# A change to a kernel

A Trainium2 kernel in raw Bass. Each change is traced through the code before it is run; then its result is given, and at the end why.

## The inputs

From the reference program:

~~~python
D_MODEL = 1024
BATCH = 1
SEQ = 256
DEPTH = 2
N_MIXERS = 2
NORM_EPS = 1e-6
GDN_K_HEADS = 8
GDN_V_HEADS = 16
GDN_HEAD_K = 128
GDN_HEAD_V = 128
GDN_CONV = 4
GDN_CHUNK = 64
GDN_QK = GDN_K_HEADS * GDN_HEAD_K
GDN_V = GDN_V_HEADS * GDN_HEAD_V
GDN_CONV_DIM = 2 * GDN_QK + GDN_V
GDN_PROJ = GDN_CONV_DIM + GDN_V + 2 * GDN_V_HEADS
SC_WIDTH = 2 * D_MODEL
SC_CONV = 3
SC_PROJ = 4 * SC_WIDTH
N_GDN_LAYERS = (DEPTH + 1) // 2
N_SC_LAYERS = DEPTH // 2
DEPTH_2 = 1
RET_HEADS = D_MODEL // 256
RET_QK_DIM = D_MODEL
RET_V_DIM = 2 * D_MODEL
RET_HEAD_QK = RET_QK_DIM // RET_HEADS
RET_HEAD_V = RET_V_DIM // RET_HEADS
RET_CHUNK = 128
ROPE_BASE = 10000.0
GN_EPS = 1e-5
CONV_DIM = D_MODEL
CONV_WIDTH = 31
LN_EPS = 1e-5
RMS_EPS = 1e-6
IN_SPLITS = (RET_QK_DIM, RET_QK_DIM, RET_V_DIM, RET_V_DIM, CONV_DIM, CONV_DIM, CONV_DIM, D_MODEL, D_MODEL)
IN_WIDTH = sum(IN_SPLITS)
_drawn_inputs = setup_inputs
def setup_inputs(seed=0):
    out = dict(first_inputs(seed))
    for name, value in second_inputs(seed + 1).items():
        if name != "x":
            out[name + "_2"] = value
    return out
def setup_inputs(seed=0):
    import zlib
    import numpy as np
    out = dict(_drawn_inputs(seed))
    spreads = {}
    factors = {'b_ada_2': 4.65,
     'pre_norm_g_2': 8.0,
     'conv_b_2': 23.637,
     'conv_ln_g_2': 8.0,
     'conv_ln_b_2': 42.948,
     'post_norm_g_2': 8.0}
    for name, (base, spread) in spreads.items():
        noise = np.random.default_rng([zlib.crc32(name.encode()), seed]).standard_normal(out[name].shape)
        drawn = base * np.exp(spread * noise) if base else spread * noise
        out[name] = __import__('jax').numpy.asarray(drawn.astype(out[name].dtype))
    for name, factor in factors.items():
        out[name] = (out[name] * factor).astype(out[name].dtype)
    return out
~~~

## The kernel

This version passes the check below. Parts that the changes do not touch are left out, as marked.

~~~python
import math
from contextlib import ExitStack
import numpy as np
import concourse.bass as bass
from concourse import mybir
F32 = mybir.dt.float32
F32R = mybir.dt.float32r
I32 = mybir.dt.int32
ACT = mybir.ActivationFunctionType
ALU = mybir.AluOpType
AX_X = mybir.AxisListType.X
P = 128
SEQ = 256
NT = SEQ // P
# ... lines 15 to 20 left out
VH, KH = 16, 8
HD = 128
GQK, GV = KH * HD, VH * HD
# ... lines 24 to 30 left out
HG = 4
NPAIR = VH // HG
# ... lines 33 to 69 left out
G_ROW = 32
def build(nc, x_in, pre_norm_w, post_norm_w, gdn_w_in, gdn_conv_w, gdn_A_log, gdn_dt_bias, gdn_norm_w, gdn_w_out,
# ... lines 72 to 74 left out
    with ctx:
        def sem(name):
            return ctx.enter_context(nc.semaphore(name))
# ... lines 78 to 80 left out
        def at(name, offset, shape, dt=F32):
            return nc.alloc_sbuf_tensor_at(name, shape, dt, offset=offset)
# ... lines 83 to 92 left out
        K = 1024
# ... lines 94 to 97 left out
        x = new("x", [P, NT, D])
        o_hT, o_yT, o_ada, o_ar = room(16 * K), room(32 * K), room(8 * K), room(64 * K)
        hT = at("hT", o_hT, [P, 2, KT, SEQ], F32R)
        hT_hi, hT_lo = hT[:, 0, :, :], hT[:, 1, :, :]
        yT_hi, yT_lo = at("yT_hi", o_yT, [P, 2 * KT, SEQ], F32R), at("yT_lo", o_yT + 16 * K, [P, 2 * KT, SEQ], F32R)
        ada = [at(f"ada{s}", o_ar + (44 + 4 * s) * K, [P, D]) for s in range(ADA)]
        ada_sum = at("ada_sum", o_ar + 32 * K, [P, ADA, D])
        const = new("const", [P, C_LOW + 1, P])
        ident, ones = const[:, C_ID, :], const[:, C_ONE, :]
        o_row = room(4 * K)
        row = at("row", o_row, [P, D])
        nw_col = new("nw_col", [P, 1])
        par = new("par", [P, 4, P])
        bg = new("bg", [P, SEQ])
        bgt = new("bgt", [P, NT, P])
        eg = new("eg", [P, NT, VH])
        nbeg = new("nbeg", [P, NT, VH])
        wdec = new("wdec", [P, VH])
        lnss, rk, epsq = (at(n, o_ada + 6 * K + 64 * s, [P, NT, KH]) for s, n in enumerate(("lnss", "rk", "epsq")))
        ngk, nb = (at(n, o_ada + 6 * K + 256 + 128 * s, [P, NT, VH]) for s, n in enumerate(("ngk", "nb")))
        acols = new("acols", [P, 4])
        mod = new("mod", [P, 3 * KT])
        gain1, gain2 = new("gain1", [P, 2 * KT]), new("gain2", [P, KT])
        eps_r, eps_n = new("eps_r", [P, 1]), new("eps_n", [P, 1])
        warm = new("warm", [P, 3])
        ss, ms, part, rstd, yss = new("ss", [P, 4]), new("ms", [P, 4]), new("part", [P, 4]), new("rstd", [P, 4]), new("yss", [P, NT, D // CW2])
        o_ss, o_rs = new("o_ss", [P, NT, VH]), new("o_rs", [P, NT, VH])
        freq = new("freq", [P, 1])
        gst, gmv, grs, gnm = new("gst", [P, NT, 6]), new("gmv", [P, NT, 2]), new("grs", [P, NT]), new("gnm", [P, NT])
        xn = at("xn", o_ar, [P, NT, D])
        hx = at("hx", o_ar + 8 * K, [P, KT, SEQ])
        junk = at("junk", o_ar + 8 * K, [P, NT, D])
# ... lines 130 to 135 stand in the diff
        ba_raw = at("ba_raw", o_ar + 32 * K, [P, KT, P])
        ba_hi = at("ba_hi", o_ar + 36 * K, [P, KT, P], F32R)
        ba_lo = at("ba_lo", o_ar + 40 * K, [P, KT, P], F32R)
        gz, gl, gs = (at(f"gate{s}", o_ar + (44 + s) * K, [P, SEQ]) for s in range(3))
        LT = at("LT", o_yT, [P, NT, VH, P])
        Lq = at("Lq", o_yT + 16 * K, [P, BS * BS])
        Tq = at("Tq", o_yT + 20 * K, [P, BS * BS])
        outer = at("outer", o_ada + 7 * K, [P, BS // 2 * BS // 2])
        Tc = at("Tc", o_yT + 24 * K, [P, NT * VH, 2 * BS])
        S1 = at("S1", o_raw + 16 * K, [P, VH, P])
        S = [qkvT[:, 0:VH, 0:P], S1[:, :, :]]
        E = at("E", o_ada, [P, NT, HG, P])
        nbT = at("nbT", o_ada + 4 * K, [NT * VH, P])
        nbq = at("nbq", o_ada + 4 * K + 512, [P, BS])
        keep = at("keep", o_ada + 5 * K, [P, P])
        Z5 = [at(f"Z5{q}", o_ada + 512 * q, [P, HG, BS]) for q in range(2)]
        Z6 = [at(f"Z6{q}", o_ada + (1 + q) * K, [P, HG, 2 * BS]) for q in range(2)]
        ktok = at("ktok", o_row, [P, KH, HD])
        kdec, R, U, V, s1 = (at(n, o_hT + 2 * s * K, [P, HG, P]) for s, n in enumerate(("kdec", "R", "U", "V", "s1")))
        qS = [at(f"qS{q}", o_hT + (10 + 2 * q) * K, [P, HG, P]) for q in range(2)]
        osq = [at("osq0", o_hT + 14 * K, [P, HG, P]), at("osq1", o_ada + 4 * K, [P, HG, P])]
        sc_u = at("sc_u", o_ar + 16 * K, [P, 2, SEQ])
        sc_cu = at("sc_cu", o_ar + 18 * K, [P, 2, SEQ])
        sc_v = at("sc_v", o_ar + 20 * K, [P, 2, SEQ])
        sc_y = at("sc_y", o_ar + 22 * K, [P, 2, SEQ])
        sc_z = at("sc_z", o_ar + 24 * K, [P, 2, SEQ])
        sc_yz = at("sc_yz", o_ar + 26 * K, [P, 2, SEQ])
        sc_cb = at("sc_cb", o_ar + 4 * K, [P, 2, SEQ])
        sc_zs = at("sc_zs", o_ar + 6 * K, [P, 2, SEQ])
        sc_part = at("sc_part", o_ar, [P, 2, 2, SEQ])
        mod_t = at("mod_t", o_ar + 16 * K, [P, D])
        mod_p = at("mod_p", o_ar + 20 * K, [P, 3 * KT, P // BS])
        fold = at("fold", o_ar + 21 * K, [P, BS])
        aP = at("aP", o_ar, [P, KT, CPAD + SEQ])
        cv = at("cv", o_ar + 9728, [P, KT, SEQ])
        o_q = o_ar + 9728 + 8 * K
# ... lines 172 to 177 left out
        cT_hi, cT_lo = at("cT_hi", o_ar, [P, KT, SEQ], F32R), at("cT_lo", o_q + 24 * K, [P, KT, SEQ], F32R)
# ... lines 179 to 185 left out
        pos_i = at("pos_i", o_ar + 28 * K, [P, SEQ], I32)
        ang, turn = at("ang", o_ar + 29 * K, [P, SEQ]), at("turn", o_ar + 30 * K, [P, 2, SEQ])
# ... lines 188 to 190 left out
        def bank(b, inner=SEQ):
            return psum[:, b, :].rearrange("p (a n) -> p a n", n=inner)
        raw_ready = [sem(f"raw_ready{s}") for s in range(RING)]
        hi_ready, lo_ready = sem("hi_ready"), sem("lo_ready")
        half_done = sem("half_done")
        bank_free = sem("bank_free")
        ada_ready = [sem(f"ada_ready{s}") for s in range(ADA)]
        ada_used = sem("ada_used")
        x_loaded = [sem(f"x_loaded{t}") for t in range(NT)]
        vecs_loaded, small_loaded, ba_loaded, rope_loaded = (
            sem(n) for n in ("vecs_loaded", "small_loaded", "ba_loaded", "rope_loaded"))
        row_loaded, decay_loaded, cleared, padded = (
            sem(n) for n in ("row_loaded", "decay_loaded", "cleared", "padded"))
        small_turned, small_ready = sem("small_turned"), sem("small_ready")
        pre_ss, pre_rstd, xn_ready = sem("pre_ss"), sem("pre_rstd"), sem("xn_ready")
        turned, hx_ready, hhi_ready, h_ready = (
            sem(n) for n in ("turned", "hx_ready", "hhi_ready", "h_ready"))
        y_ready, post_rstd = sem("y_ready"), sem("post_rstd")
        x_ready = sem("x_ready")
        out_done = sem("out_done")
        y_squared, first_done = sem("y_squared"), sem("first_done")
        post_std, pre_std, ln_rstd, o_std, gn_std = (
            sem(n) for n in ("post_std", "pre_std", "ln_rstd", "o_std", "gn_std"))
        taps_loaded = sem("taps_loaded")
        ident_loaded, gain_loaded = sem("ident_loaded"), sem("gain_loaded")
        lnss_ready, ngk_ready, nb_ready = sem("lnss_ready"), sem("ngk_ready"), sem("nb_ready")
        nbT_ready, blocks_out, turned_out, solve_loaded = (
            sem(n) for n in ("nbT_ready", "blocks_out", "turned_out", "solve_loaded"))
        tap0, tap_step, qkv_ready = sem("tap0"), sem("tap_step"), sem("qkv_ready")
        ba_hi_ready, ba_lo_ready, ba_done = sem("ba_hi_ready"), sem("ba_lo_ready"), sem("ba_done")
        beta_ready, gate_v, gate_a, g_ready = (
            sem(n) for n in ("beta_ready", "gate_v", "gate_a", "g_ready"))
        bg_turned, bgt_ready, eg_ready = sem("bg_turned"), sem("bgt_ready"), sem("eg_ready")
# ... lines 224 to 231 stand in the diff
        w5_done, z5_ready, t5_done, t5_ready = (
            sem(n) for n in ("w5_done", "z5_ready", "t5_done", "t5_ready"))
        w6_done, z6_ready, s6_done, s6_ready = (
            sem(n) for n in ("w6_done", "z6_ready", "s6_done", "s6_ready"))
        kdec_ready, u_done, u_ready, o0_done, s1_done, s1_ready = (
            sem(n) for n in ("kdec_ready", "u_done", "u_ready", "o0_done", "s1_done", "s1_ready"))
        ks_done, r_ready, qs_ready, vn_done, vn_ready, o1_done = (
            sem(n) for n in ("ks_done", "r_ready", "qs_ready", "vn_done", "vn_ready", "o1_done"))
        oa_ready, ob_ready, osqa_ready, osqb_ready, o_var = (
            sem(n) for n in ("oa_ready", "ob_ready", "osqa_ready", "osqb_ready", "o_var"))
        o_rstd, og_ready = sem("o_rstd"), sem("og_ready")
        yT_turned, yhi_ready, y_op_ready = sem("yT_turned"), sem("yhi_ready"), sem("y_op_ready")
        sc_cu_ready, sc_act, sc_step = sem("sc_cu_ready"), sem("sc_act"), sem("sc_step")
        mod_done, mod_ready, gain2_ready = sem("mod_done"), sem("mod_ready"), sem("gain2_ready")
        glu_ready, ang_step, ang_ready, trig_ready = (
            sem(n) for n in ("glu_ready", "ang_step", "ang_ready", "trig_ready"))
        rp_step = sem("rp_step")
        sco_done, st_ready, ro_done, gn_step, gn_ready = (
            sem(n) for n in ("sco_done", "st_ready", "ro_done", "gn_step", "gn_ready"))
        rg_ready = sem("rg_ready")
        ln_sum_step = sem("ln_sum_step")
        cv_step, mean_done, xc_ready, a2_ready, var_done, ln_step = (
            sem(n) for n in ("cv_step", "mean_done", "xc_ready", "a2_ready", "var_done", "ln_step"))
        lna_ready, lns_ready, lnz_ready = sem("lna_ready"), sem("lns_ready"), sem("lnz_ready")
        chi_ready, cop_ready, mg_ready, mhi_ready, mop_ready = (
            sem(n) for n in ("chi_ready", "cop_ready", "mg_ready", "mhi_ready", "mop_ready"))
        qs_done, o1_ready, gn_rec, ln_mean = (
            sem(n) for n in ("qs_done", "o1_ready", "gn_rec", "ln_mean"))
        gate_diag, gate_row, row_mul = sem("gate_diag"), sem("gate_row"), sem("row_mul")
        block = ctx.enter_context(nc.Block())
        step_b = BS * P + BS
        step_h = NB * step_b
        l_dram = nc.dram_tensor("l_scratch", (NT * VH * step_h,), F32, kind="Internal").ap()
# ... lines 265 to 270 stand in the diff
            return w[:, :, :].rearrange("p k n -> p (k n)").rearrange("p (k n) -> p k n", n=CW2)
        def loop(eng, n, step):
            if n == 1:
                step(0)
            else:
                with eng.Fori(0, n) as i:
                    step(i)
        def heads(ap, n):
            return ap.rearrange("p (a n) -> p a n", a=1).to_broadcast([P, n, ap.shape[-1]])
        def twos(ap):
            return ap.rearrange("p (n r) -> p n r", r=2)
        def over(ap, rows, n):
            return ap.rearrange("p (a n) -> p a n", n=1).to_broadcast([rows, ap.shape[-1], n])
        @block.sync
        def _(sp):
            def cols(w, r0, c, n=CC):
                return w[r0:r0 + D, bass.ds(c, n)].rearrange("(k p) n -> p k n", p=P)
            def wide_cols(w, r0, c):
                return w[r0:r0 + KH2 * P, bass.ds(c, CW2)].rearrange("(k p) n -> p k n", p=P)
            def chunk(g, slot, src, wait=True):
                if wait:
                    sp.wait_ge(lo_ready, g * 2 - 2 * (RING - 1))
                o = raw[slot][:, :, :] if src.shape[-1] == CC else wide(raw[slot])
                sp.dma_start(o, src).then_inc(raw_ready[slot], 16)
            def phase(name, where, with_ada=False, start=0, of=cols):
                g0 = FIRST[name]
                def step(i):
                    for j in range(4):
                        w, r0, c = where(i, j)
                        g = i * 4 + (g0 + j)
                        chunk(g, j, of(w, r0, c))
                        if with_ada and j < ADA:
# ... lines 303 to 320 left out
            sp.dma_start(vecs[:, 0, :], gdn_conv_w[0].rearrange("j (n p) -> (j n) p", p=P)).then_inc(taps_loaded, 16)
            def qkv_cols(c):
                return cols(gdn_w_in[0], 0, QKV[c] * CC)
            chunk(0, 0, qkv_cols(0), wait=False)
            chunk(1, 1, qkv_cols(1), wait=False)
            chunk(2, 2, qkv_cols(2), wait=False)
            ba0 = GQKV + GV
            sp.wait_ge(padded, 1)
            sp.dma_start(ba_raw[:, :, 0:VH], cols(gdn_w_in[0], 0, ba0, VH)).then_inc(ba_loaded, 16)
            sp.dma_start(ba_raw[:, :, G_ROW:G_ROW + VH], cols(gdn_w_in[0], 0, ba0 + VH, VH)).then_inc(ba_loaded, 16)
            chunk(3, 3, qkv_cols(3), wait=False)
            for at_row, v in ((V_PRE2, pre_norm_g_2), (V_BADA, b_ada_2), (V_CB, conv_b_2),
                              (V_LG, conv_ln_g_2), (V_LB, conv_ln_b_2), (V_C, c_2)):
                n = v.shape[0] * v.shape[1] // P
                sp.dma_start(vecs[at_row:at_row + n, 1, :], v.rearrange("l (k p) -> (l k) p", p=P)).then_inc(vecs_loaded, 16)
            sp.dma_start(vecs[V_SC:P, 1, :], sc_conv_w[0].rearrange("j (n p) -> (j n) p", p=P)).then_inc(vecs_loaded, 16)
            sp.dma_start(vecs[:, 2, :], conv_w_2[0, 0:16].rearrange("j (n p) -> (j n) p", p=P)).then_inc(vecs_loaded, 16)
            sp.dma_start(vecs[0:120, 3, :], conv_w_2[0, 16:CW].rearrange("j (n p) -> (j n) p", p=P)).then_inc(vecs_loaded, 16)
            sp.dma_start(acols[G_ROW:G_ROW + VH, 0:1], gdn_A_log.rearrange("l h -> h l")).then_inc(small_loaded, 16)
            sp.dma_start(acols[G_ROW:G_ROW + VH, 1:2], gdn_dt_bias.rearrange("l h -> h l")).then_inc(small_loaded, 16)
            sp.dma_start(freq[:, :], freqs).then_inc(small_loaded, 16)
            sp.dma_start(const[:, 2:C_LOW + 1, :], masks[:, 2:C_LOW + 1, :]).then_inc(small_loaded, 16)
            sp.dma_start(nw_col[:, :], gdn_norm_w.rearrange("l d -> d l")).then_inc(small_loaded, 16)
            def blocks_out_and_in(p):
                for c in range(NT):
                    at_h = (VH * c + HG * p) * step_h
                    sp.wait_ge(lt_ready, NT * p + c + 1)
                    sp.dma_start(scratch(l_dram, at_h, [[P, P], [step_h, HG], [1, P]]), LT[:, c, HG * p:HG * (p + 1), :]).then_inc(blocks_out, 16)
                sp.wait_ge(blocks_out, 16 * NT * (p + 1))
                for c in range(NT):
                    at_h = (VH * c + HG * p) * step_h
                    q0 = (VH * c + HG * p) * NB
# ... lines 353 to 367 stand in the diff
            def blocks_home():
                sp.wait_ge(solve_step, 2 * (BS - 1) + 1)
                sp.dma_start(t_dram, Tq[:, :]).then_inc(blocks_out, 16)
                sp.wait_ge(sq_turned, 1)
                sp.dma_start(s_dram, Lq[:, :]).then_inc(turned_out, 16)
                sp.wait_ge(blocks_out, 16 * (NT * NPAIR + 1))
                sp.wait_ge(filled, T_SIDE)
                for b in range(NB - 1):
# ... lines 376 to 382 stand in the diff
                        rows = slice(b * BS, (b + 1) * BS)
                        sp.dma_start(S[c][rows, :, rows], scratch(s_dram, (c * VH * NB + b) * BS * BS, [[BS, BS], [NB * BS * BS, VH], [1, BS]])).then_inc(s_loaded[c], 16)
            def two_halves(w):
                return lambda i, j: (w, j % 2 * D, i * 512 + j // 2 * CC)
            def two_pieces(w, c0):
                return lambda i, j: (w, j % 2 * (KH2 * P), i * 1024 + (c0 + j // 2 * CW2))
            def four_pieces(w):
                return lambda i, j: (w, j * (KH2 * P), i * CW2)
            for j in (0, 1, 3, 2):
                if j == 3:
                    blocks_home()
                if j == 2:
                    sp.wait_ge(vn_ready, NPAIR)
                chunk(FIRST["gdn_out"] + j, j, wide_cols(gdn_w_out[0], j * (KH2 * P), 0))
            sp.dma_start(row[:, :], post_norm_w[0:1, :].to_broadcast([P, D])).then_inc(row_loaded, 16)
            phase("gdn_out", four_pieces(gdn_w_out[0]), start=1, of=wide_cols)
            sp.wait_ge(y_op_ready, KT)
            phase("sc_in", lambda i, j: (sc_w_in[0], 0, i * CC + (0, 2 * SCW, SCW, 3 * SCW)[j]), with_ada=True)
            sp.wait_ge(x_ready, NT * OUT_PIECES)
            sp.dma_start(row[:, :], post_norm_w[1:2, :].to_broadcast([P, D])).then_inc(row_loaded, 16)
            sp.dma_start(decay[:, :, :], decays).then_inc(decay_loaded, 16)
            sp.dma_start(pos_i[:, :], positions_2.to_broadcast([P, SEQ])).then_inc(rope_loaded, 16)
            phase("sc_out", four_pieces(sc_w_out[0]), of=wide_cols)
            win = w_in_2[0]
            o_k, o_v, o_zr, o_uv, o_ug, o_zc, o_g = 0, 2 * D, 4 * D, 6 * D, 7 * D, 8 * D, 9 * D
            phase("glu", lambda i, j: (win, 0, i * 512 + ((o_uv if j % 2 else o_ug) + j // 2 * CC)))
            sp.wait_ge(x_ready, 2 * NT * OUT_PIECES)
            sp.dma_start(row[:, :], post_norm_g_2[0:1, :].to_broadcast([P, D])).then_inc(row_loaded, 16)
            phase("qk", lambda i, j: (win, 0, i * 1024 + (o_k + j * CC)))
            phase("v", two_pieces(win, o_v), of=wide_cols)
            phase("zret", two_pieces(win, o_zr), of=wide_cols)
            phase("zconv", lambda i, j: (win, 0, o_zc + j * CC))
# ... lines 415 to 426 left out
        def _(pe):
# ... lines 428 to 537 left out
                    for i in range(COUNT[name] // 4):
                        step(i)
                elif loop_beside is not None:
                    n = COUNT[name] // 4
                    with pe.Fori(0, n - KT // 4) as i:
                        step(i)
                    with pe.Fori(0, KT // 4) as i:
                        step(i + (n - KT // 4), i)
                else:
                    loop(pe, COUNT[name] // 4, step)
            def keep_clock(times):
                for _ in range(times):
                    pe.matmul(bank(1, P)[:, 0:C_LOW + 1, :], ident, const[:, 0:C_LOW + 1, :], start=True, stop=True)
            def pre_norm(n, fill=(0, 0)):
                for t in range(NT):
                    keep_clock(fill[t])
                    for k in range(KT):
                        if k % KH2 == 0:
                            pe.wait_ge(xn_ready, (NT * n + t) * 2 + k // KH2 + 1)
                        mm = pe.transpose(bank(4 + k // 2, P)[:, k % 2 * NT + t, :], xn[:, t, k * P:(k + 1) * P], ident)
                        if t == NT - 1 and k % 2:
                            mm.then_inc(turned, 1)
            pe.wait_ge(ident_loaded, 16)
            pe.wait_ge(gain_loaded, 16)
            pe.transpose(psum[:, 7, 0:2 * KT], vecs[0:2 * KT, 1, :], ident[0:2 * KT, 0:2 * KT]).then_inc(small_turned, 1)
            pe.wait_ge(taps_loaded, 16)
            pe.transpose(psum[:, 3, 0:P], vecs[:, 0, :], ident).then_inc(small_turned, 1)
            pre_norm(0)
            def squares(n):
                pe.wait_ge(sq_ready, n + 1)
                for m in range(2):
                    for t in range(NT):
# ... lines 570 to 587 stand in the diff
                if p:
                    pe.wait_ge(pt_ready, n - NT + 1)
                else:
                    pe.wait_ge(lnss_ready, 1)
                qk = qkvT[:, 0:2 * KT, :].rearrange("p (s n) t -> p s n t", s=2)
                for e in range(2):
                    mm = pe.matmul(bank((5, 7)[c])[:, e, :].rearrange("p (s n) -> p s n", s=2), qkvT[:, KT + 2 * p + e, cs], qk[:, :, 2 * p + e, cs],
                                   start=True, stop=True)
                mm.then_inc(kq_ready, 1)
            def beside_qkv(c):
                if 2 <= c < 6:
                    squares(c - 2)
                if c == 2:
                    pe.wait_ge(ba_lo_ready, 1)
                    for k in range(KT):
                        mm = product(psum[:, 6, 0:SEQ], ba_hi[:, k, :], ba_lo[:, k, :], hT_hi[:, k, :], hT_lo[:, k, :], k == 0, k == KT - 1)
                    mm.then_inc(ba_done, 1)
                if c == 3:
                    pe.wait_ge(vecs_loaded, VECS)
                    for n in range(3):
                        r = 120 if n == 2 else P
                        mm = pe.transpose(bank(5, P)[:, n, 0:r], vecs[0:r, n + 1, :], ident[0:r, 0:r])
                    mm.then_inc(small_turned, 1)
                if c == 5:
                    pe.wait_ge(g_ready, NT)
                    for t in range(NT):
                        mm = pe.transpose(bank(6, P)[:, t, :], bg[:, t * P:(t + 1) * P], ident)
# ... lines 615 to 629 stand in the diff
                if c == 0:
                    pe.wait_ge(pt_ready, NT * NPAIR)
                if c < 4:
                    squares(4 + c)
                if c == 0:
                    for n in range(2):
                        for a in range(HG):
                            mm = pe.transpose(bank(5 + n, P)[:, a, :], qkvT[:, KT + HG * n + a, 0:P], ident)
                        mm.then_inc(k_turned, 1)
                if 1 <= c < 5:
                    pe.wait_ge(qkv_ready, COUNT["qkv"])
                    for n in (2 * c - 2, 2 * c - 1):
                        t, q = n // NPAIR, n % NPAIR
                        if n < 2:
                            pe.wait_ge(ktok_ready, n + 1)
                        else:
                            pe.wait_ge(vb_ready, n - 1)
                        for a in range(HG):
                            mm = pe.transpose(bank(5 + n % 2, P)[:, a, :], qkvT[:, 2 * KT + HG * q + a, t * P:(t + 1) * P], ident)
                        mm.then_inc(v_turned, 1)
                if c == Z_AHEAD - 2:
                    pe.wait_ge(vb_ready, 2 * NPAIR - 1)
            wide_phase("z", hT_hi, hT_lo, beside=beside_z, upto=Z_AHEAD)
            def halves_of(e):
                return slice(2 * e * BS, (2 * e + 1) * BS), slice((2 * e + 1) * BS, (2 * e + 2) * BS)
            def level5_w(n):
                p, c = GROUPS[n]
                if n == 0:
                    pe.wait_ge(bank_free, 4 + FIRST["z"] + Z_AHEAD - 1)
                    pe.wait_ge(tc_loaded, 16 * (NB - 1))
                else:
                    pe.wait_ge(z5_ready, n)
                for a in range(HG):
                    h = HG * p + a
                    for e in range(2):
                        lo, hi = halves_of(e)
                        mm = pe.matmul(bank(0, BS)[hi, a, :], LT[lo, c, h, hi], Tc[lo, c * VH + h, 0:BS], start=True, stop=True)
# ... lines 667 to 682 left out
            def level6_w(n):
# ... lines 684 to 687 left out
                for a in range(HG):
                    h = HG * p + a
                    mm = pe.matmul(bank(2, 2 * BS)[lower, a, :], LT[upper, c, h, lower], Tc[upper, c * VH + h, :], start=True, stop=True)
# ... lines 691 to 700 left out
            def apply(p, stage):
# ... lines 702 to 706 left out
                if stage == 1:
                    pe.wait_ge(s6_ready, GROUPS.index((p, 0)) + 1)
                    if p == 0:
                        pe.wait_ge(vb_ready, 2 * NPAIR)
# ... lines 711 to 716 left out
                if stage == 2:
                    pe.wait_ge(u_ready, p + 1)
                    pe.wait_ge(kdec_ready, p + 1)
                    if p == 0:
                        pe.wait_ge(masked, NT * NPAIR)
# ... lines 722 to 738 left out
            def turn_y(q):
                pe.wait_ge(og_ready, q + 1)
                for kp in (2 * q, 2 * q + 1):
                    if kp >= 2:
                        pe.wait_ge(y_op_ready, kp - 1)
                    else:
                        pe.wait_ge(s6_ready, 2 * NPAIR)
                    for k in range(2):
                        for t in range(NT):
                            mm = pe.transpose(bank(2 + kp % 2, P)[:, 2 * k + t, :], zo[:, t, (2 * kp + k) * P:(2 * kp + k + 1) * P], ident)
                    mm.then_inc(yT_turned, 1)
            for r in range(ROUNDS):
# ... lines 751 to 758 left out
                for p in range(NPAIR):
# ... lines 760 to 767 left out
                for p in range(NPAIR):
# ... lines 769 to 817 left out
            def turn_two(c):
                for kp in (2 * c, 2 * c + 1):
# ... lines 820 to 823 left out
                    for k in range(2):
                        for t in range(NT):
                            mm = pe.transpose(bank(4 + kp % 4, P)[:, 2 * k + t, :], vt[:, t, (2 * kp + k) * P:(2 * kp + k + 1) * P], ident)
# ... lines 827 to 849 left out
        def _(act):
# ... lines 851 to 878 left out
            def x_squares(n, t):
                for q in range(2):
# ... lines 881 to 885 left out
                    act.activation(junk[:, t, c], x[:, t, c], ACT.Square, scale=D ** -0.5, accum_out=ss[:, 2 * t + q:2 * t + q + 1]).then_inc(pre_ss, 1)
                act.wait_ge(pre_ss, (NT * n + t) * 2 + 2)
                act.wait_ge(pre_rstd, (NT * n + t) * 2 + 1)
                act.activation(ms[:, t:t + 1], ss[:, 2 * t + 1:2 * t + 2], ACT.Sqrt, bias=part[:, t:t + 1]).then_inc(pre_std, 1)
            def pre_norm(n, gain=None):
# ... lines 891 to 895 left out
                for kp in range(KT // 2):
                    if n < 2:
                        act.wait_ge(turned, KT // 2 * n + kp + 1)
                        for k in range(2):
                            i = act.activation(hT_hi[:, 2 * kp + k, :], bank(4 + kp)[:, k, :], ACT.Copy, scale=gain(2 * kp + k))
# ... lines 901 to 909 left out
            def y_square(n, b, block, t):
                act.wait_ge(y_ready, 4 * n + 2 * block + t + 1)
                return act.activation(junk[:, t, block * CW2:(block + 1) * CW2], psum[:, b + t, :], ACT.Square, scale=D ** -0.5,
                                      accum_out=yss[:, t, block:block + 1])
            def y_root(t):
                act.activation(ms[:, 2 + t:3 + t], yss[:, t, 1:2], ACT.Sqrt, bias=part[:, 2 + t:3 + t]).then_inc(post_std, 1)
            def y_norm(n, name):
                mid, last = COUNT[name] // 2 - 1, COUNT[name] - 1
                b0 = FIRST_BANK.get(name, 0)
                def each(i, j, done):
                    c = 4 * i + j
                    if c == mid:
                        y_square(n, b0, 0, 0)
                        y_square(n, b0, 0, 1).then_inc(bank_free, COUNT[name] // 2)
                    if c == last:
                        b = (b0 + 2) % 4
                        y_square(n, b, 1, 0).then_inc(y_squared, 1)
                        act.wait_ge(y_squared, n + 1)
                        act.wait_ge(post_rstd, 3 * n + 1)
                        y_root(0)
                        if n < 2:
                            x_squares(n + 1, 0)
                        y_square(n, b, 1, 1).then_inc(bank_free, COUNT[name] // 2)
                        act.wait_ge(bank_free, 4 + FIRST[name] + COUNT[name])
                        y_root(1)
                        if n < 2:
                            x_squares(n + 1, 1)
                return each
            def col(v):
                return lambda k: par[:, 1, v + k:v + k + 1]
            act.wait_ge(cleared, 1)
            act.activation(warm[:, 2:3], eps_r[:, :], ACT.Sqrt)
            pre_norm(0, lambda k: gain1[:, k:k + 1])
            act.wait_ge(small_ready, 2)
            gr = slice(G_ROW, G_ROW + VH)
            def exponentials(p):
                if p == 0:
                    act.wait_ge(wd_sub, 1)
                    act.activation(eg[:, :, :], bgt[:, :, gr], ACT.Exp)
                    act.activation(rk[:, :, :], lnss[:, :, :], ACT.Exp, scale=-0.5)
# ... lines 950 to 960 stand in the diff
                    act.activation(E[:, c, :, :], E[:, c, :, :], ACT.Exp, scale=-1.0).then_inc(e_ready, 1)
            def silu(c):
                act.wait_ge(bank_free, 4 + c + 1)
                act.activation(qkvT[:, 2 * QKV[c]:2 * QKV[c] + 2, :], cacc[c % 2][:, :, :], ACT.Silu).then_inc(qkv_ready, 1)
            def squares(n):
                if n < 4:
                    act.wait_ge(qkv_ready, n + 1)
                if n >= 2:
                    act.wait_ge(l2_sum, n - 1)
                act.activation(sq[n % 2][:, :, :], qkvT[:, 2 * QKV[n]:2 * QKV[n] + 2, :], ACT.Square).then_inc(sq_ready, 1)
            act.activation(warm[:, 0:1], eps_r[:, :], ACT.Silu)
            for c in range(COUNT["qkv"]):
                split_hi(0, 0, c + 1, 1)
                if c == 6:
                    act.wait_ge(l2_sum, KT // 2)
                    act.activation(lnss[:, :, :].rearrange("p t n -> p (t n)"), psum[:, 7, 0:NT * KH], ACT.Ln, bias=eps_r[:, :]).then_inc(lnss_ready, 1)
                if c in (8, 10, 12, 14):
                    exponentials((c - 8) // 2)
                split_hi(0, 0, c + 2, 0)
                if c == 11:
                    act.wait_ge(small_turned, 4)
                    act.activation(nbT[:, :], psum[0:NT * VH, 6, 0:P], ACT.Copy).then_inc(nbT_ready, 1)
                act.wait_ge(half_done, 2 * c + 6)
                if c >= 2:
                    act.wait_ge(qkv_ready, c - 1)
                for m in range(2):
                    w = (GCONV - 1) * 32 + 2 * QKV[c] + m
                    a = act.activation(cacc[c % 2][:, m, :], bank(c % 4)[:, m, :], ACT.Copy, scale=par[:, 0, w:w + 1])
                a.then_inc(tap0, 1)
                if c == 1:
                    act.wait_ge(ba_loaded, 32)
# ... lines 992 to 996 left out
                if c == 3:
# ... lines 998 to 1000 left out
                    act.activation(bg[0:VH, :], psum[0:VH, 6, 0:SEQ], ACT.Sigmoid).then_inc(beta_ready, 1)
                    act.activation(acols[gr, 2:3], acols[gr, 0:1], ACT.Exp).then_inc(gate_a, 1)
                    act.wait_ge(gate_v, 2)
                    act.activation(gl[gr, :], gl[gr, :], ACT.Exp, scale=-1.0).then_inc(gate_a, 1)
                    act.wait_ge(gate_a, 2)
                    act.activation(gs[gr, :], gl[gr, :], ACT.Ln, bias=1.0).then_inc(gate_a, 1)
# ... lines 1007 to 1009 left out
            def beside_z(i, j, done):
# ... lines 1011 to 1016 left out
                if 1 <= c < 5:
                    for n in (2 * c - 2, 2 * c - 1):
                        t, q = n // NPAIR, n % NPAIR
                        act.wait_ge(v_turned, n + 1)
                        for a in range(HG):
                            h = HG * q + a
                            v = act.activation(qkvT[:, 2 * KT + h, t * P:(t + 1) * P], bank(5 + n % 2, P)[:, a, :], ACT.Copy, scale=bgt[:, t, h:h + 1])
# ... lines 1024 to 1029 left out
            def level5(n):
# ... lines 1031 to 1033 left out
                act.activation(Tc[BS:2 * BS, c * VH + HG * p:c * VH + HG * (p + 1), 0:BS], bank(1, BS)[BS:2 * BS, 0:HG, :], ACT.Copy)
# ... lines 1035 to 1042 left out
            def apply(p, stage):
# ... lines 1044 to 1054 left out
                if stage == 3:
# ... lines 1056 to 1058 left out
                    for a in range(HG):
                        h = HG * p + a
                        i = act.activation(qS[p % 2][:, a, :], b1[:, a, :], ACT.Copy, scale=eg[:, 1, h:h + 1])
# ... lines 1062 to 1074 left out
            def turn_y(q):
                for kp in (2 * q, 2 * q + 1):
                    act.wait_ge(yT_turned, kp + 1)
                    act.activation(yT_hi[:, 2 * kp:2 * kp + 2, :], bank(2 + kp % 2), ACT.Copy, scale=nw_col[:, :]).then_inc(yhi_ready, 1)
            for r in range(ROUNDS):
# ... lines 1080 to 1082 left out
                for p in range(NPAIR):
                    if r == STAGE1[p] + 7:
                        turn_y(p)
                for p in range(NPAIR):
# ... lines 1087 to 1099 left out
            def sc_each(i, j, done):
                g = FIRST["sc_in"]
                if j == 2:
                    act.wait_ge(sc_cu_ready, i + 1)
                    for m in range(2):
                        w = par[:, 1, bass.ds(i * 2 + (V_SC + (SCONV - 1) * 16 + m), 1)]
                        a = act.activation(sc_v[:, m, :], sc_cu[:, m, :], ACT.Copy, scale=w)
# ... lines 1107 to 1145 left out
            def group_norm(h):
# ... lines 1147 to 1149 left out
                act.activation(grs[:, :], gmv[:, :, 1], ACT.Sqrt, bias=eps_n[:, :]).then_inc(gn_std, 1)
                act.wait_ge(gn_rec, 2 * (h + 1))
                for t in range(NT):
# ... lines 1153 to 1155 left out
                    act.activation(og[t][:, :], psum[:, 4 + n % 4, :], ACT.Identity, scale=grs[:, t:t + 1], bias=gnm[:, t:t + 1]).then_inc(gn_ready, 1)
# ... lines 1157 to 1177 left out
            def layer_norm(i, j, done):
# ... lines 1179 to 1184 left out
                if c == 3:
                    act.wait_ge(var_done, 1)
                    act.activation(lnm[:, 1, :], psum[:, 7, 0:SEQ], ACT.Sqrt, scale=1.0 / D, bias=eps_n[:, :]).then_inc(ln_step, 1)
                if c == 4:
                    for n in range(KT):
                        act.wait_ge(lns_ready, n // 2 + 1)
                        act.activation(cv[:, n, :], cv[:, n, :], ACT.Silu, scale=par[:, 1, V_LG + n:V_LG + n + 1],
                                       bias=par[:, 1, V_LB + n:V_LB + n + 1]).then_inc(lna_ready, 1)
# ... lines 1193 to 1205 left out
        def _(pool):
# ... lines 1207 to 1214 left out
            for n in range(NT * NPAIR):
                p, c = n // NT, n % NT
                mine = PT[:, c, HG * p:HG * (p + 1), :]
                pool.wait_ge(pt_ready, n + 1)
                pool.tensor_tensor(mine, mine, heads(keep[:, :], HG), ALU.mult).then_inc(masked, 1)
# ... lines 1220 to 1228 left out
            for p in range(NPAIR):
# ... lines 1230 to 1256 left out
        def _(dve):
# ... lines 1258 to 1364 left out
            dve.memset(bg[:, :], 0.0).then_inc(cleared, 1)
# ... lines 1366 to 1377 left out
            gr = slice(G_ROW, G_ROW + VH)
# ... lines 1379 to 1395 left out
            def products(p):
                for c in range(NT):
                    n = NT * p + c
                    dve.wait_ge(e_ready, n + 1)
                    dve.wait_ge(kq_ready, n + 1)
                    kq = psum[:, (5, 7)[c], :].rearrange("p (e s n) -> p e s n", e=2, s=2)
                    for s, o, done in ((1, LT, lt_ready), (0, PT, pt_ready)):
                        for e in range(2):
                            two = slice(HG * p + 2 * e, HG * p + 2 * e + 2)
                            i = dve.scalar_tensor_tensor(out=o[:, c, two, :], in0=E[:, c, 2 * e:2 * e + 2, :], scalar=rk[:, c, 2 * p + e:2 * p + e + 1],
                                                         in1=heads(kq[:, e, s, :], 2), op0=ALU.mult, op1=ALU.mult)
                        i.then_inc(done, 1)
            for c in range(COUNT["qkv"]):
                if c == 6:
                    dve.wait_ge(bg_turned, 2)
                    dve.tensor_copy(bgt[:, :, :], bank(6, P)[:, 0:NT, :]).then_inc(bgt_ready, 1)
                    dve.wait_ge(bgt_ready, 1)
                    dve.wait_ge(lnss_ready, 1)
                    for t in range(NT):
                        i = dve.scalar_tensor_tensor(out=twos(ngk[:, t, :]), in0=over(lnss[:, t, :], P, 2), scalar=-0.5,
                                                     in1=twos(bgt[:, t, gr]), op0=ALU.mult, op1=ALU.subtract)
# ... lines 1417 to 1419 left out
                    dve.tensor_tensor(wdec[:, :], psum[:, 6, SEQ:SEQ + VH], ngk[:, 0, :], ALU.add).then_inc(wd_sub, 1)
# ... lines 1421 to 1431 left out
                if c == 4:
# ... lines 1433 to 1437 left out
                    for t in range(NT):
                        cs = slice(t * P, (t + 1) * P)
                        dve.tensor_tensor_scan(bg[gr, cs], const[gr, C_ONE, :], gz[gr, cs], 0.0, ALU.mult, ALU.add).then_inc(g_ready, 1)
# ... lines 1441 to 1444 left out
                if c == 9:
                    dve.wait_ge(eg_ready, 1)
                    for t in range(NT):
                        i = dve.scalar_tensor_tensor(out=twos(nb[:, t, :]), in0=twos(bgt[:, t, 0:VH]), scalar=-1.0,
# ... lines 1449 to 1453 left out
            def solve_op(j, second):
# ... lines 1455 to 1459 left out
                if not second:
                    col = L3[:, j, j + 1:BS].rearrange("p (r c) -> p r c", c=1).to_broadcast([P, n, m])
                    row_j = T3[:, j:j + 1, 0:m].to_broadcast([P, n, m])
# ... lines 1463 to 1471 left out
            def beside_z(i, j, done):
                c = 4 * i + j
                if c == 0:
                    dve.wait_ge(solve_loaded, 16 * (NT * NPAIR + 1))
                    dve.wait_ge(filled, EYE)
                    L3 = Lq[:, :].rearrange("p (j i) -> p j i", i=BS)
                    dve.tensor_tensor(L3, L3, nbq[:, :].rearrange("p (j i) -> p j i", j=1).to_broadcast([P, BS, BS]), ALU.mult).then_inc(solve_step, 1)
# ... lines 1479 to 1513 left out
            def apply(p, stage):
# ... lines 1515 to 1538 left out
                if stage == 7:
# ... lines 1540 to 1543 left out
                    rs = o_rs[:, :, hs].rearrange("p t (h d) -> p t h d", d=1).to_broadcast([P, NT, HG, HD])
# ... lines 1545 to 1551 left out
            for r in range(ROUNDS):
                if r < 8:
                    level5(r)
                for p in range(NPAIR):
# ... lines 1556 to 1559 left out
                for p in range(NPAIR):
# ... lines 1561 to 1622 left out
            def modulation(n):
                before = ADA * (KT + 1) + 2 * n
                if n == 0:
                    dve.tensor_reduce(fold[:, :], ident.rearrange("p (q c) -> p c q", c=BS), AX_X, ALU.add).then_inc(ada_used, 1)
# ... lines 1627 to 1682 left out
            def glu_each(i, j, done):
# ... lines 1684 to 1689 left out
                if c == 2:
                    for k in range(KT):
                        d = dve.tensor_scalar(gdiag[:, k, :], ident, mod[:, 2 * KT + k:2 * KT + k + 1], None, ALU.mult)
# ... lines 1693 to 1704 left out
            cos2, sin2 = (trig[:, s, :].rearrange("p (a n) -> p a n", a=1).to_broadcast([P, 2, SEQ]) for s in range(2))
# ... lines 1706 to 1755 left out
            mean, inv = (lnm[:, s, :].rearrange("p (a n) -> p a n", a=1).to_broadcast([P, 2, SEQ]) for s in range(2))
# ... lines 1757 to 1836 left out
def kernel(**inputs):
# ... lines 1838 to 1845 left out
    for name, a in given:
        arrays[f"in_{name}_dram"] = a
        args.append(nc.dram_tensor(f"in_{name}_dram", a.shape, _mybir.dt.from_np(a.dtype), kind="ExternalInput").ap())
    out = nc.dram_tensor("out_0_dram", (1, SEQ, D), F32, kind="ExternalOutput").ap()
# ... lines 1850 to 1852 left out
~~~

## The check

Each version is built for the chip and then run in the instruction-level simulator with its race detector on. The run must end, and the outputs must be finite and agree with the reference within bounds. A version can fail by a data race, a semaphore race, a deadlock, NaN or inf, wrong values, a read of memory that it has not written, or a refusal by the build. The simulator fills memory that was never written with NaN and refuses most reads of bytes that still belong to an earlier tile.

## Change 1, to the kernel above

~~~diff
--- before.py
+++ after.py
@@ -130,6 +130,7 @@
         vecs = at("vecs", o_ada + 4 * K, [P, 4, P])
         qkvT = at("qkvT", o_ar, [P, 4 * KT, SEQ])
         zo = at("zo", o_ar + 32 * K, [P, NT, GV])
+        G = at("G", o_ar + 32 * K, [P, VH, SEQ])
         PT = at("PT", o_ar + 48 * K, [P, NT, VH, P])
         cacc = [at(f"cacc{s}", o_yT + (24 + 2 * s) * K, [P, 2, SEQ]) for s in range(2)]
         sq = [at(f"sq{s}", o_yT + (28 + 2 * s) * K, [P, 2, SEQ]) for s in range(2)]
@@ -224,8 +225,8 @@
         sq_ready, l2_sum, epsq_ready = sem("sq_ready"), sem("l2_sum"), sem("epsq_ready")
         v_turned, vb_ready, k_turned, ktok_ready = (
             sem(n) for n in ("v_turned", "vb_ready", "k_turned", "ktok_ready"))
-        grow_ready, kq_ready, fall_ready, e_ready, lt_ready, pt_ready, masked = (
-            sem(n) for n in ("grow_ready", "kq_ready", "fall_ready", "e_ready", "lt_ready", "pt_ready", "masked"))
+        grow_loaded, kq_ready, fall_ready, e_ready, lt_ready, pt_ready, masked = (
+            sem(n) for n in ("grow_loaded", "kq_ready", "fall_ready", "e_ready", "lt_ready", "pt_ready", "masked"))
         wd_sub, filled = sem("wd_sub"), sem("filled")
         solve_step, sq_turned, tc_loaded = sem("solve_step"), sem("sq_turned"), sem("tc_loaded")
         s_loaded = [sem(f"s_loaded{c}") for c in range(NT)]
@@ -265,6 +266,7 @@
         t_dram = nc.dram_tensor("t_scratch", (P, BS * BS), F32, kind="Internal").ap()
         s_dram = nc.dram_tensor("s_scratch", (P, BS * BS), F32, kind="Internal").ap()
         nb_dram = nc.dram_tensor("nb_scratch", (P, BS), F32, kind="Internal").ap()
+        g_dram = nc.dram_tensor("g_scratch", (VH, SEQ), F32, kind="Internal").ap()
         def scratch(ap, offset, dims):
             return bass.AP(tensor=ap.tensor, offset=offset, ap=dims)
         def wide(w):
@@ -353,15 +355,21 @@
                     sp.dma_start(Lq[q0:q0 + HG * NB, :].rearrange("q (j i) -> q j i", i=BS),
                                  scratch(l_dram, at_h, [[step_b, HG * NB], [P, BS], [1, BS]])).then_inc(solve_loaded, 16)
             for g in range(RING, FIRST["gdn_out"]):
+                if g == 10:
+                    sp.wait_ge(g_ready, NT)
+                    sp.dma_start(g_dram, bg[G_ROW:G_ROW + VH, :]).then_inc(turned_out, 16)
                 if g < FIRST["z"]:
                     chunk(g, g % RING, qkv_cols(g))
                 else:
                     c = g - FIRST["z"]
                     chunk(g, g % RING, wide_cols(gdn_w_in[0], c % 2 * (KH2 * P), GQKV + c // 2 * CW2))
+                if g == 10:
+                    sp.wait_ge(turned_out, 16)
+                    sp.dma_start(G[:, :, :], scratch(g_dram, 0, [[0, P], [SEQ, VH], [1, SEQ]])).then_inc(grow_loaded, 16)
                 if g == 16:
                     sp.wait_ge(nbT_ready, 1)
                     sp.dma_start(nb_dram.rearrange("(n b) i -> n (b i)", b=NB), nbT[:, :]).then_inc(turned_out, 16)
-                    sp.wait_ge(turned_out, 16)
+                    sp.wait_ge(turned_out, 32)
                     sp.dma_start(nbq[:, :], nb_dram).then_inc(solve_loaded, 16)
                 if g in (13, 15, 17, 19):
                     blocks_out_and_in((g - 13) // 2)
@@ -376,7 +384,7 @@
                     odd = b % 2
                     sp.dma_start(Tc[b * BS:(b + 1) * BS, :, odd * BS:(odd + 1) * BS],
                                  scratch(t_dram, b * BS * BS, [[BS, BS], [NB * BS * BS, NT * VH], [1, BS]])).then_inc(tc_loaded, 16)
-                sp.wait_ge(turned_out, 32)
+                sp.wait_ge(turned_out, 48)
                 for c in range(NT):
                     sp.wait_ge(filled, S_BASE + c)
                     for b in range(NB):
@@ -570,18 +578,6 @@
                         col = n // 4 * (NT * KH) + t * KH + 2 * (n % 4) + m
                         mm = pe.matmul(psum[:, 7, col:col + 1], sq[n % 2][:, m, t * P:(t + 1) * P], ones[:, 0:1], start=True, stop=True)
                 mm.then_inc(l2_sum, 1)
-            def gates_of_rows(p, c):
-                b = (4, 6)[c]
-                pe.wait_ge(bgt_ready, 1)
-                pe.wait_ge(wd_sub, 1)
-                if p:
-                    pe.wait_ge(e_ready, NT * p - 1 + c)
-                if p == 2 and c == 1:
-                    pe.wait_ge(nbT_ready, 1)
-                for a in range(HG):
-                    g = G_ROW + HG * p + a
-                    mm = pe.matmul(bank(b, P)[:, a, :], bgt[:, c, g:g + 1].to_broadcast([P, P]), ident, start=True, stop=True)
-                mm.then_inc(grow_ready, 1)
             def keys_by_queries(p, c):
                 n, cs = NT * p + c, slice(c * P, (c + 1) * P)
                 pe.wait_ge(qkv_ready, 5 + p)
@@ -615,15 +611,11 @@
                     mm.then_inc(bg_turned, 1)
                     pe.matmul(psum[:, 6, SEQ:SEQ + VH], bg[:, P - 1:P].to_broadcast([P, P]), ident[:, G_ROW:G_ROW + VH], start=True,
                               stop=True).then_inc(bg_turned, 1)
-                if 6 <= c < 14:
-                    p, odd = (c - 6) // 2, c % 2
-                    gates_of_rows(p, odd)
-                    if odd:
-                        for cs in range(NT):
-                            keys_by_queries(p, cs)
+                if 6 <= c < 14 and c % 2:
+                    for cs in range(NT):
+                        keys_by_queries((c - 6) // 2, cs)
                 if c == 10:
                     pe.wait_ge(nb_ready, 1)
-                    pe.wait_ge(e_ready, 4)
                     pe.transpose(psum[0:NT * VH, 6, 0:P], nb[:, :, :].rearrange("p t n -> p (t n)"), ident).then_inc(small_turned, 1)
             phase("qkv", hT_hi, hT_lo, True, operand=(h_ready, 0), beside=beside_qkv)
             def beside_z(c):
@@ -950,11 +942,11 @@
                     act.activation(wdec[:, :], wdec[:, :], ACT.Exp).then_inc(eg_ready, 1)
                 else:
                     act.wait_ge(pt_ready, NT * p)
+                act.wait_ge(grow_loaded, 16)
                 for c in range(NT):
-                    act.wait_ge(grow_ready, NT * p + c + 1)
                     for a in range(HG):
                         g = G_ROW + HG * p + a
-                        i = act.activation(E[:, c, a, :], bank((4, 6)[c], P)[:, a, :], ACT.Relu, scale=-1.0, bias=bgt[:, c, g:g + 1])
+                        i = act.activation(E[:, c, a, :], G[:, HG * p + a, c * P:(c + 1) * P], ACT.Relu, scale=-1.0, bias=bgt[:, c, g:g + 1])
                     i.then_inc(fall_ready, 1)
                 for c in range(NT):
                     act.wait_ge(fall_ready, NT * p + c + 1)
~~~

### Trace

**1. The hunks in order.**
- Buffer `G` is added at `o_ar + 32 * K`, `[P, VH, SEQ]` fp32: 16·256·4 = 16 KiB, bytes 32K to 48K of the arena. It shares bytes with `zo`, `ba_raw`, `ba_hi`, `ba_lo`, `gz`, `gl`, `gs`.
- Semaphore `grow_ready` becomes `grow_loaded`; the number of semaphores is unchanged.
- DRAM scratch `g_dram` is added, `(VH, SEQ)`.
- SP at g == 10: wait `g_ready`, store `bg` rows to `g_dram` (`turned_out` +16), chunk 10, wait 16, load `G` broadcast (`grow_loaded` +16). The later `turned_out` waits become 32 and 48.
- PE: `gates_of_rows` goes, with banks 4 and 6 and its waits on `bgt_ready`, `wd_sub`, `e_ready`, `nbT_ready`. The `e_ready, 4` wait before the `nb` transpose goes as well.
- ACT: the Relu reads `G` instead of PSUM and waits `grow_loaded`.

**2. Are the values the same?** The old matmul had `bgt[:, c, g:g+1]` broadcast as stationary and `ident` as moving, so out[m, n] = bgt[n, c, g], the decay of token n of chunk c on every partition. `bgt` is the transpose of `bg`, so this equals `bg[G_ROW + h, c*P + n]`. The store takes `bg[G_ROW:G_ROW + VH, :]`, a [16, 256] block. The load `[[0, P], [SEQ, VH], [1, SEQ]]` gives G[m, h, t] = g_dram[h, t]. The read uses `G[:, HG * p + a, c * P:(c + 1) * P]`. For p = 0, a = 0, c = 0 that is head 0, tokens 0..127; for p = 3, a = 3, c = 1 it is head 15, tokens 128..255. The bias remains `bgt[:, c, g]`. Values agree.

**3. Operands.** The DMAs are SBUF to DRAM and DRAM to SBUF, with no cast. Only the source repeats, and the Trainium skill, in the DMA page, permits a repeating source. The destination's leading dimension is 128 partitions, and each element is named once. ACT reads SBUF, writes SBUF, with a `[P, 1]` bias. All are legal; 16 heads of 256 elements stay inside `G`.

**4. May `G` overwrite the earlier tiles in 32K..48K?** SP waits `g_ready` ≥ NT = 2, which both `tensor_tensor_scan` operations increment, one per t; their completion ends the reads of `gz`. `gz` comes from the gate chain: ACT's Ln reads `gl`, writes `gs` and increments `gate_a`. Part of the DVE consumer is left out, but the scans depend on `gz`. That chain begins with the product in bank 6, after `ba_done`; PE waited `ba_lo_ready`, which follows the splitting of `ba_raw`. So the reads of `ba_raw`, `ba_hi`, `ba_lo` precede `g_ready`. The printed order covers the area up to 47K. `PT` begins exactly at 48K, where `G` ends.

**5. Is `bg` complete when stored?** Rows 32..47 are what the two scans write, columns 0..127 and 128..255. The wait of 2 covers both. `G` is loaded only after `sp.wait_ge(turned_out, 16)`, the full completion of the store.

**6. May `zo` overwrite `G` too early?** The last `G` reads are in `exponentials(3)`, in ACT's c == 14 trip. ACT then waits `fall_ready` up to 8 before its Exps, which increment `e_ready` to 8. A later ACT write into `zo` follows that wait; a DVE write after `products(3)` follows `e_ready` 8. The z evacuation lines are left out, but either of these engines is ordered. `ada` slots load only in `sc_in`, much later.

**7. `turned_out` counts.** At g == 10: 0 to 16, waited. At g == 16: `nb_dram` store makes 32, waited as 32. In `blocks_home`: `s_dram` makes 48, waited as 48. Each is waited before the next is issued, so no two DMAs share the count in flight. `grow_loaded` receives one DMA only and is awaited at 16.

**8. Can SP at g == 10 deadlock?** Before it, chunks 0..9 are issued; chunk 9 waits `lo_ready` ≥ 12. `g_ready` comes from DVE's c == 4 trip, which needs ACT c == 3 and PE c == 2, all fed by chunks already issued. Then chunk 10 waits `lo_ready` ≥ 14, both halves of chunk 6. ACT stops on `grow_loaded` only in its c == 8 trip; by then it has made the high halves of chunk 8 and more, so chunk 6 does not depend on the stopped point. DVE c == 9 and `nb_ready` come behind the new wait, since `products(0)` at c == 8 waits `e_ready`, but the `G` load does not depend on them, so they are not held in a circle. No cycle shows.

**9. Removed waits, bank 6.** At c == 10 the `nb` transpose writes bank 6. The latest earlier readers are DVE's `bgt` copy and the `wdec` add. PE waits `nb_ready`, made by DVE after `eg_ready`; ACT incremented that after waiting `wd_sub`, the add's own increment. Both reads precede. The next writer is the key transpose at z c == 0, bank 5 + 1 = 6, against ACT's `nbT` read at c == 11. PE waits `pt_ready` 8, which needs `e_ready` 8 from ACT's c == 14 trip; the Trainium skill describes ScalarE's queue as strict FIFO, so the older read has ended.

**10. Removed waits, banks 4, 5 and 7.** Bank 4 loses its only use in this stretch. For p ≥ 1 `keys_by_queries` waits `pt_ready` n − 1: n = 2 waits 1, n = 3 waits 2, n = 7 waits 6, each the previous products of the same bank. For p = 0, bank 7's reader is the Ln, closed by `lnss_ready`.
Bank 5 held the `vecs` transposes of c == 3. Who copied them out, and was `bgt_ready` or `wd_sub` what ordered that copy before the first keys at c == 7? The copying line is left out. What remains includes `g_ready` at c == 5 and `qkv_ready` ≥ 5, reached only after `bank_free` ≥ 9, which follows the evacuation of chunk 4. A copy in a trip up to 4 is probably covered; nothing printed shows a later copy. This stays the soft spot.

**11. ACT's lost wait.** `grow_ready` also implied `bgt_ready`. For p = 0 ACT waits `wd_sub`, which DVE raises after its own `bgt_ready` wait, so the `bgt` bias is written. `E` reuse is still guarded by `pt_ready` ≥ NT·p.

**12. Weighing.** No certain fault appears. The riskiest new access is the `G` load over the gate and `ba` tiles, closed by `sp.wait_ge(g_ready, NT)`. The remaining risk is a race on bank 5 at the first keys through an unseen copy. The forecast is that the version passes.

Verdict before the run: it passes the check (chance of passing: 84 in 100).

### Result

The version passed the check. It also gave the right result on a Trainium2 chip.

## Why change 1 passed

A near version failed with a semaphore race:

~~~text
SemaphoreRace: Activation (I-5791) waits for semaphore $172 grow_loaded >= 16, which can be met by SP (I-227) (incremented it to 16) and also by SP (I-230) (incremented it to 64): on hardware the wait may pass after either.
~~~

From that version to this one:

~~~diff
--- before.py
+++ after.py
@@ -366,6 +366,5 @@
                 if g == 10:
                     sp.wait_ge(turned_out, 16)
-                    for p in range(NPAIR):
-                        sp.dma_start(G[:, HG * p:HG * (p + 1), :], scratch(g_dram, HG * p * SEQ, [[0, P], [SEQ, HG], [1, SEQ]])).then_inc(grow_loaded, 16)
+                    sp.dma_start(G[:, :, :], scratch(g_dram, 0, [[0, P], [SEQ, VH], [1, SEQ]])).then_inc(grow_loaded, 16)
                 if g == 16:
                     sp.wait_ge(nbT_ready, 1)
@@ -613,6 +612,7 @@
                     pe.matmul(psum[:, 6, SEQ:SEQ + VH], bg[:, P - 1:P].to_broadcast([P, P]), ident[:, G_ROW:G_ROW + VH], start=True,
                               stop=True).then_inc(bg_turned, 1)
-                if 6 <= c < 14:
-                    keys_by_queries((c - 6) // 2, c % 2)
+                if 6 <= c < 14 and c % 2:
+                    for cs in range(NT):
+                        keys_by_queries((c - 6) // 2, cs)
                 if c == 10:
                     pe.wait_ge(nb_ready, 1)
@@ -943,5 +943,5 @@
                 else:
                     act.wait_ge(pt_ready, NT * p)
-                act.wait_ge(grow_loaded, 16 * (p + 1))
+                act.wait_ge(grow_loaded, 16)
                 for c in range(NT):
                     for a in range(HG):
~~~

The new load of `G` is easiest to break in its completion count. The passing code issues one DMA, `sp.dma_start(G[:, :, :], ...).then_inc(grow_loaded, 16)`. ACT waits `act.wait_ge(grow_loaded, 16)`, so only that DMA can meet the wait, and 16 means all of `G` has landed.

The near version issued NPAIR = 4 DMAs back to back on the same semaphore, total 64, and ACT waited `16 * (p + 1)`. The message names the wait >= 16, which fits p = 0, with SP I-227 (to 16, likely the first piece) and I-230 (to 64, likely the fourth) both able to meet it. Nothing between the four issues orders their completions.

The deciding rule is in the message and in the Trainium skill's DMA page: a DMA's 16 comes from up to 16 engines finishing independently, so a wait for part of the total on a semaphore shared by DMAs in flight can pass before the wanted one has landed. On a chip ACT could then read stale bytes in `G`; that was not run for the near version.

The reused `turned_out` stays safe because each increment is awaited (16, 32, 48) before SP issues the next. The overlay on the gate and `ba` tiles is ordered by `sp.wait_ge(g_ready, NT)`.

The trace in hindsight. The forecast was right. Step 7 decided it: "`grow_loaded` receives one DMA only and is awaited at 16" is the difference from the near version that the message concerns (the moved `keys_by_queries` calls do not touch that semaphore), though step 12 ranked the overlay of step 4 as the riskier point.

Recounted: `lo_ready` 12 and 14, `pt_ready` 1, 2 and 6, and the 16 KiB of `G` all hold.

Steps 4, 6, 8 and 10 rest partly on left-out lines: the gate consumer, the writers of `zo`, other parts of the DVE trips and the copy out of bank 5. The passing check settles the bank 5 doubt for the simulator; the correct chip run showed no harm there.

To carry over. When a matmul broadcast is replaced by a DMA round trip, count how many DMAs can be in flight on each completion semaphore: a wait for part of the total does not say which of them has landed, while one DMA per semaphore, or a wait before the next issue, does.
